# A change to a kernel

A Trainium2 kernel in Tile for eight cores. Each change is traced through the code before it is run; then its result is given, and at the end why.

## The inputs

From the reference program:

~~~python
D_MODEL = 1024
BATCH = 1
SEQ = 256
DEPTH = 2
PLE_DIM = 256
N_HEADS = 16
HEAD_DIM = 64
ATT_DIM = N_HEADS * HEAD_DIM
NSA_KV_HEADS = 4
NSA_KV_DIM = NSA_KV_HEADS * HEAD_DIM
CMP_BLOCK = 32
CMP_STRIDE = 16
CMP_HIDDEN = 256
SEL_BLOCK = 64
SEL_TOPN = 16
WINDOW = 512
NSA_Q_BLOCK = 64
NSA_PROJ = ATT_DIM + 6 * NSA_KV_DIM + 3 * N_HEADS
MOBA_KV_HEADS = 4
MOBA_KV_DIM = MOBA_KV_HEADS * HEAD_DIM
MOBA_BLOCK = 256
MOBA_TOPK = 3
MOBA_Q_BLOCK = 16
N_GROUPS = 4
EXPERTS_PER_GROUP = 8
N_EXPERTS = N_GROUPS * EXPERTS_PER_GROUP
TOPK_IN_GROUP = 2
D_EXPERT = 128
NORM_EPS = 1e-6
FORCED_SCORE = 1e9
kernel_name = 'hybrid_nsa_moba_yoco_hmoe'
~~~

The reference program's inputs, by name, type and shape, before any split over the cores:

~~~text
x: bfloat16 [1, 256, 1024]
p: bfloat16 [2, 1, 256, 256]
ln_mix: bfloat16 [2, 1024]
ln_ffn: bfloat16 [2, 1024]
ln_ple: bfloat16 [2, 1024]
a_w_in: bfloat16 [1, 1024, 2608]
a_q_norm: bfloat16 [1, 64]
a_k_norm: bfloat16 [1, 3, 64]
a_ck_pos: bfloat16 [1, 32, 64]
a_ck_w1: bfloat16 [1, 2048, 256]
a_ck_w2: bfloat16 [1, 256, 64]
a_cv_pos: bfloat16 [1, 32, 64]
a_cv_w1: bfloat16 [1, 2048, 256]
a_cv_w2: bfloat16 [1, 256, 64]
a_w_out: bfloat16 [1, 1024, 1024]
kv_norm: bfloat16 [1024]
w_kv_shared: bfloat16 [1024, 512]
k_norm_shared: bfloat16 [64]
b_w_q: bfloat16 [1, 1024, 1024]
b_q_norm: bfloat16 [1, 64]
b_w_out: bfloat16 [1, 1024, 1024]
moe_w_group: bfloat16 [2, 1024, 4]
moe_b_group: bfloat16 [2, 4]
moe_w_expert: bfloat16 [2, 1024, 32]
moe_b_expert: bfloat16 [2, 32]
moe_w_gate: bfloat16 [2, 32, 1024, 128]
moe_w_up: bfloat16 [2, 32, 1024, 128]
moe_w_down: bfloat16 [2, 32, 128, 1024]
ple_w_proj: bfloat16 [2, 256, 1024]
ple_w_gate: bfloat16 [2, 1024, 1024]
~~~

## The kernel

This version passes the check below. Parts that the changes do not touch are left out, as marked.

~~~python
import numpy as np
import ml_dtypes
import concourse.bass as bass
from concourse import mybir
BF = mybir.dt.bfloat16
F32 = mybir.dt.float32
A = mybir.AluOpType
ACT = mybir.ActivationFunctionType
X = mybir.AxisListType.X
GROUPS = [list(range(8))]
CORES = ("core_a", "core_b", "hbm")
NEG = -1e30
# ... lines 13 to 15 left out
def input_shard_spec():
    moe = (None, CORES, None, None)
# ... lines 18 to 28 left out
def consts():
    k = np.arange(128)
    ident = np.eye(128, dtype=np.float32)
# ... lines 32 to 34 left out
    blk = np.zeros((128, 128))
# ... lines 36 to 45 left out
    kaug = np.zeros((33, 2, 256))
    for b in range(2):
        kaug[b, b] = 1
# ... lines 49 to 52 left out
    kaug = np.concatenate([kaug.reshape(33, 512), kc], axis=1).astype(bf)
    qaug = np.zeros((8, 33, 2, 256), dtype=bf)
    for core in range(8):
        for h in range(2):
            r = SLOPES[core * 2 + h]
            for i in range(3):
                p = np.float32(r).astype(bf)
                qaug[core, 2 + i, h] = p
# ... lines 61 to 65 left out
    return c, kaug, qaug.reshape(8 * 33, 512), sel.reshape(8 * 32, 512)
def kernel(tc, ins, outs):
    nc = tc.nc
    with (
        tc.sbuf_pool(name="sb", bufs=1) as sb,
# ... lines 71 to 77 stand in the diff
        self.sb, self.wk, self.psp = sb, wk, psp
    def T(self, name, shape, dt=BF, tag=None):
        return self.sb.tile(shape, dt, name=name, tag=tag or name)
    def W(self, tag, shape, dt=F32, bufs=2):
        return self.wk.tile(shape, dt, tag=tag, name=tag, bufs=bufs)
    def P(self, shape, dt=F32, big=False):
        if big:
            return self.psp.tile(shape, dt, tag="big", name="big", bufs=2)
        return self.psp.tile(shape, dt, tag="mm", name="mm", bufs=4)
    def mm(self, out, l, r, start, stop):
        self.nc.tensor.matmul(out, l, r, start=start, stop=stop, skip_group_check=True)
    def gather(self, out, in_, **pat):
        tc = self.tc
        with tc.collective(replica_groups=GROUPS, shared_outs=[out], sems=1) as cc:
            inc = cc.remote_dma_broadcast_einops(out, in_, remote_sem=cc.sems[0], **pat)
# ... lines 93 to 120 stand in the diff
        pid = self.pid = nc.partition_id()
        c, kaug, qaug, sel = consts()
        q, q3 = nc.sync, nc.gpsimd
# ... lines 124 to 129 stand in the diff
        self.ident, self.ones, self.blk = call[:, 0:128], call[:, 128:256], call[:, 256:384]
        self.mask, self.maskT = call[:, 384:512], call[:, 512:640]
        self.cmT, self.cm = call[:, 640:896], call[:, 896:928]
# ... lines 133 to 176 stand in the diff
            q.dma_start(out=out, in_=wi[:, bass.ds(c0, n)].rearrange("(k p) f -> p k f", p=128))
        self.wq = T("wq", [128, 8, 128])
        self.wkk = T("wkk", [128, 8, 128])
        self.wcc = T("wcc", [128, 8, 128])
# ... lines 181 to 183 left out
        sect(self.wq[:, :, 0:128], pid * 128, 128)
        self.w1 = []
        for n in ("k", "v"):
            w = T("w1" + n, [128, 8, 256])
            q.dma_start(out=w[:], in_=ins[f"a_c{n}_w1"][0].rearrange("(c p) f -> p c f", p=128))
# ... lines 189 to 198 stand in the diff
            q3.dma_start(out=w[:], in_=ins[f"a_c{n}_w2"][0].rearrange("(c p) f -> p c f", p=128))
            self.w2.append(w)
        self.xo = T("xo", [32, 1024])
        q3.dma_start(out=self.xo[:], in_=ins["x"][0, bass.ds(pid * 32, 32)])
# ... lines 203 to 218 stand in the diff
            self.brow.append(b)
# ... lines 220 to 242 stand in the diff
        src = (self.ins["a_w_out"] if i == 0 else self.ins["b_w_out"])[0].rearrange("(k p) f -> p k f", p=128)
        for k in range(lo, hi):
            self.load(self.wo[i][:, k], src[:, k], gate)
    def load_gu(self, i, lo, hi, gate=None):
        if lo == 0:
            self.wg[i] = self.T(f"wg{i}", [128, 4, 8, 128], tag="wg")
            self.wu[i] = self.T(f"wu{i}", [128, 4, 8, 128], tag="wu")
        for e in range(lo, hi):
            for w, n in ((self.wg[i], "moe_w_gate"), (self.wu[i], "moe_w_up")):
                self.load(w[:, e].rearrange("p (a j) f -> p a (j f)", j=2), self.ins[n][i, e].rearrange("(a p j) f -> p a (j f)", a=4, j=2), gate)
    def load_wd(self, i, gate=None):
        self.wd[i] = self.T(f"wd{i}", [128, 4, 1024], tag="wd")
        for e in range(4):
            self.load(self.wd[i][:, e], self.ins["moe_w_down"][i, e], gate)
    def load_wpp(self, i, gate=None):
        self.wpp[i] = self.T(f"wpp{i}", [128, 2, 1024], tag="wpp")
# ... lines 259 to 261 left out
    def load_wpg(self, i, gate=None):
        self.wpg[i] = self.T(f"wpg{i}", [128, 8, 1024], tag="wpg")
# ... lines 264 to 266 left out
    def load_l1(self, gate=None):
        self.wqb = self.T("wqb", [128, 8, 128])
        self.load(self.wqb[:].rearrange("p (a j) f -> p a (j f)", j=2), self.ins["b_w_q"][0].rearrange("(a p j) f -> p a (j f)", a=4, j=2), gate)
        self.wkb = self.T("wkb", [128, 8, 128])
        g = self.pid // 2
        for lo in (0, 64):
# ... lines 273 to 275 left out
    def rsqrt(self, tag, ps, n, shape):
        l = self.W(tag + "l", shape)
        self.act(l[:], ps, ACT.Ln, bias=self.eps[:shape[0]], scale=1.0 / n)
        r = self.W(tag + "r", shape)
        self.act(r[:], l[:], ACT.Exp, scale=-0.5)
        return r
# ... lines 282 to 288 left out
    def resid(self, name, halves, square=True):
        nc = self.nc
        h = self.T(name, [128, 256], F32)
        sq = self.W("nsq", [128, 256], BF)
        for z, ps in enumerate(halves):
# ... lines 294 to 300 left out
    def sumsq(self, sq):
        ps = self.P([128, 32])
# ... lines 303 to 307 left out
    def layer0_in(self):
# ... lines 309 to 313 left out
        self.xnT = self.T("xnT", [128, 8, 256])
        self.act(junk[:], self.xs[:, 0], ACT.Square, accum_out=ss[:, 0:1])
        nc.vector.scalar_tensor_tensor(out=junk2[:], in0=self.xs[:, 1], scalar=1.0, in1=self.xs[:, 1], op0=A.mult, op1=A.mult, accum_out=ss[:, 1:2])
        for t in range(2):
            r = self.rsqrt("xr", ss[:, t:t + 1], 1024.0, [128, 1])
            nc.vector.tensor_scalar(out=xn[:, t], in0=self.xs[:, t], scalar1=r[:], scalar2=None, op0=A.mult)
            for hf in range(2):
                ps = self.P([128, 4, 128], BF)
# ... lines 322 to 324 left out
                if hf == 0:
                    nc.vector.tensor_tensor(
                        out=self.xnT[:, 0:4, t * 128:(t + 1) * 128], in0=ps[:],
                        in1=self.lmixf[:, 0:4].unsqueeze(2).to_broadcast([128, 4, 128]), op=A.mult)
                else:
                    for k in range(4):
                        self.act(self.xnT[:, 4 + k, t * 128:(t + 1) * 128], ps[:, k], ACT.Copy, scale=self.lmixf[:, 4 + k:5 + k])
    def own_x(self):
        nc = self.nc
        ps = self.P([128, 8, 32], BF)
        for a in range(4):
            for j in range(2):
# ... lines 337 to 351 stand in the diff
        for k in range(8):
            self.mm(psc[:], self.wcc[:, k], self.xnT[:, k], k == 0, k == 7)
        pp = self.P([128, 2, 8], BF)
        self.k2 = []
        for i in range(2):
            t2 = self.T(f"k2{i}", [128, 272])
            lo = 64 * i
            nc.tensor.transpose(pp[:, i], self.pos[i][:], self.ident[0:8, 0:8])
            nc.vector.memset(t2[:, 256:272], 0.0)
            nc.vector.tensor_copy(t2[:, 256:272:2], pp[:, i])
# ... lines 362 to 373 stand in the diff
        nc.vector.memset(self.va[:], 1.0)
        self.gate = self.T("gate", [128, 2, 6], F32)
        for t in range(2):
# ... lines 377 to 383 stand in the diff
        self.act(ge[:], gflat, ACT.Exp, scale=-1.0)
        nc.vector.tensor_scalar(out=ge[:], in0=ge[:], scalar1=1.0, scalar2=None, op0=A.add)
        nc.vector.reciprocal(gflat, ge[:])
    def compress_a(self):
        nc = self.nc
        ph = self.P([128, 4, 17])
        for i in range(2):
# ... lines 391 to 407 stand in the diff
        nc.vector.tensor_tensor(out=z[:], in0=two[:, 0, :, 0:15], in1=two[:, 1, :, 1:16], op=A.add)
        nc.vector.tensor_tensor(out=z[:], in0=z[:], in1=pb[:].unsqueeze(2).to_broadcast([128, 4, 15]), op=A.add)
        u = self.T("cu", [128, 4, 15], F32)
        nc.vector.tensor_tensor(out=u[:], in0=z[:], in1=z[:], op=A.mult)
        nc.vector.tensor_scalar(out=u[:], in0=u[:], scalar1=0.044715, scalar2=1.0, op0=A.mult, op1=A.add)
        nc.vector.tensor_tensor(out=u[:], in0=u[:], in1=z[:], op=A.mult)
        nc.vector.tensor_scalar(out=u[:], in0=u[:], scalar1=-50.0, scalar2=None, op0=A.max)
        self.act(u[:], u[:], ACT.Exp, scale=-2.0 * 0.7978845608028654)
        nc.vector.tensor_scalar(out=u[:], in0=u[:], scalar1=1.0, scalar2=None, op0=A.add)
        nc.vector.reciprocal(u[:], u[:])
        hid = self.T("chid", [128, 4, 15])
        nc.vector.tensor_tensor(out=hid[:], in0=u[:], in1=z[:], op=A.mult)
        pk = self.P([64, 15])
        for hb in range(2):
            self.mm(pk[:], self.w2[0][:, hb], hid[:, hb], hb == 0, hb == 1)
        sq = self.T("csq", [64, 15])
        self.act(sq[:], pk[:], ACT.Square)
        p2 = self.P([64, 15])
        self.mm(p2[:], self.blk[0:64, 0:64], sq[:], True, True)
        r = self.rsqrt("cr", p2[:], 64.0, [64, 15])
        nc.vector.scalar_tensor_tensor(out=self.kcTa[0:64, 0:15], in0=pk[:], scalar=self.hgf[0:64, 2:3], in1=r[:], op0=A.mult, op1=A.mult)
        pv = self.P([15, 64])
        for hb in range(2):
            self.mm(pv[:], hid[:, 2 + hb], self.w2[1][:, hb], hb == 0, hb == 1)
        self.vca = self.T("vca", [15, 65])
        nc.vector.memset(self.vca[:], 1.0)
        nc.vector.tensor_copy(self.vca[:, 0:64], pv[:])
    def set_max(self, qTa, m, row, nb, qt):
        nc = self.nc
        pm = self.P([128, 2, 128], BF)
        for h in range(2):
            nc.tensor.transpose(pm[row:row + nb, h], m[:, h, 0:nb], self.ident)
# ... lines 440 to 445 stand in the diff
            s = self.P([128, 2, nb, nk], big=(n * nk > 512))
            for h in range(2):
                for b in range(nb):
                    self.mm(s[:, h, b], qTa[:, h, qt * 128:qt * 128 + 128], kTa[:, b, 0:nk], True, False)
# ... lines 450 to 458 stand in the diff
            n = 2 * nb
            o = self.T(f"pt{tag}{kt}", [128, 2, nb, nq])
            s = self.P([128, 2, nb, nq], big=(n * nq > 512))
            for h in range(2):
                for b in range(nb):
                    self.mm(s[:, h, b], kTa[:, b, kt * 128:kt * 128 + 128], qTa[:, h, kt * 128:256], True, False)
                    self.mm(s[:, h, b, 0:128], self.ident, self.maskT, False, True)
                if n * nq > 512:
                    self.act(o[:, h], s[:, h], ACT.Exp)
            if n * nq <= 512:
# ... lines 469 to 478 stand in the diff
            for h in range(2):
                self.mm(sc[:, qt, h, 0:15], self.qTa[:, h, qt * 128:qt * 128 + 128], self.kcTa[:, 0:15], True, False)
                self.mm(sc[:, qt, h, 0:15], self.ident, self.cm[:, qt * 16:qt * 16 + 15], False, True)
        mc = self.W("mc", [128, 2, 2], F32)
# ... lines 483 to 543 stand in the diff
        halves = []
        for z in range(2):
            ps = self.P([128, 4, 32])
            for q in range(4):
                a, j = 2 * z + q // 2, q % 2
                for r in range(8):
                    self.mm(ps[:, q], self.wo[i][:, r, a * 256 + j:a * 256 + 256:2], oall[:, r], r == 0, r == 7)
            halves.append(ps[:].rearrange("p a b -> p (a b)"))
        self.resid(f"hm{i}", halves)
    def mulr(self, out, a, r):
        return self.nc.vector.tensor_tensor(out=out.rearrange("p (k t) -> p k t", k=8), in0=a.rearrange("p (k t) -> p k t", k=8),
                                     in1=r[:].unsqueeze(1).to_broadcast([128, 8, 32]), op=A.mult)
    def moe_in(self, i):
        nc = self.nc
        h = self.h
# ... lines 559 to 565 stand in the diff
        self.gather(xall[:].rearrange("p r k t -> p r (k t)"), hi[:], repeat="R p f -> S p R f")
        self.xall = xall
        xf = self.W("xff", [128, 256])
        self.mulr(xf[:], hg[:], r)
        lo = self.W("xlo", [128, 256], BF)
        nc.vector.tensor_tensor(out=lo[:], in0=xf[:], in1=hi[:], op=A.subtract)
        pr = self.P([32, 36])
        for k in range(8):
            self.mm(pr[:], hi[:, 32 * k:32 * k + 32], self.wr[i][:, k], k == 0, False)
# ... lines 575 to 607 left out
        call = self.T(f"cwall{i}", [32, 8, 32])
        self.gather(call[:], cwT[:], repeat="R p f -> S p R f")
        self.call = call
    def moe_gu(self, i, e):
        nc = self.nc
        xall = self.xall
        gu = self.P([128, 2, 256])
        for z, w in ((0, self.wg[i]), (1, self.wu[i])):
            for k in range(8):
                self.mm(gu[:, z].rearrange("p (r t) -> p r t", r=8), w[:, e, k], xall[:, :, k], k == 0, k == 7)
        t = self.W("mt", [128, 256])
        self.act(t[:], gu[:, 0], ACT.Tanh, scale=0.5)
        s = self.W("ms", [128, 256])
        nc.vector.scalar_tensor_tensor(out=s[:], in0=t[:], scalar=1.0, in1=gu[:, 0], op0=A.add, op1=A.mult)
        sv = self.T(f"ms2{i}{e}", [128, 256], tag=f"ms2{e}")
        nc.vector.tensor_tensor(out=sv[:], in0=s[:], in1=gu[:, 1], op=A.mult)
        return sv
    def moe_cb(self, i):
        cb = self.T(f"cb{i}", [128, 4, 256], tag="cb")
        for z in range(2):
            pc = self.P([128, 2, 256])
            for e in range(2):
                self.mm(pc[:, e], self.sel[:, 2 * z + e], self.call[:].rearrange("p r t -> p (r t)"), True, True)
            self.act(cb[:, 2 * z:2 * z + 2], pc[:], ACT.Copy)
        self.cb = cb
        self.y2 = [self.P([128, 4, 256], big=True) for _ in range(2)]
    def moe_down(self, i, e, sv):
        hd = self.T(f"hid{i}{e}", [128, 256], tag=f"hid{e}")
        self.nc.vector.tensor_tensor(out=hd[:], in0=sv[:], in1=self.cb[:, e], op=A.mult)
# ... lines 637 to 655 stand in the diff
            for q in range(2):
                o = y[:, :, 4 * z + 2 * q:4 * z + 2 * q + 2].rearrange("p r k t -> p k r t")
                src = self.y2[z][:, 2 * q:2 * q + 2].rearrange("p k (r t) -> p k r t", r=8)
                if q == 0:
                    self.ev_y = nc.vector.tensor_copy(o, src)
                else:
                    self.act(o, src, ACT.Copy)
        self.gather(yall[:], y[:].rearrange("p s k t -> p s (k t)"), rearrange="R p S f -> S p R f")
        self.yall = yall
    def moe_out(self, i):
        halves = []
        for z in range(2):
            ps = self.P([128, 128])
# ... lines 669 to 672 left out
    def ple_pre(self, i):
        nc = self.nc
        pt = self.P([128, 2, 32], BF)
# ... lines 676 to 679 left out
        ps = self.P([128, 8, 32])
        for a in range(4):
            for j in range(2):
                for k in range(2):
                    self.mm(ps[:, 2 * a + j], self.wpp[i][:, k, a * 256 + j:a * 256 + 256:2], pT[:, k], k == 0, k == 1)
        pp = self.T(f"pp{i}", [128, 256], F32)
        nc.vector.tensor_scalar(out=pp[:], in0=ps[:].rearrange("p a b -> p (a b)"), scalar1=0.5, scalar2=None, op0=A.mult)
        return pp
    def ple(self, i, pp):
        nc = self.nc
        h = self.h
# ... lines 691 to 697 stand in the diff
        sq = self.W("nsq", [128, 256], BF)
        for z in range(2):
            sl = slice(128 * z, 128 * z + 128)
            ps = self.P([128, 4, 32])
            for q in range(4):
                a, j = 2 * z + q // 2, q % 2
                for k in range(8):
                    self.mm(ps[:, q], self.wpg[i][:, k, a * 256 + j:a * 256 + 256:2], xp[:, 32 * k:32 * k + 32], k == 0, k == 7)
            t = self.W("pt", [128, 128])
            self.act(t[:], ps[:].rearrange("p a b -> p (a b)"), ACT.Tanh, scale=0.5)
            u = self.W("pu", [128, 128])
            nc.vector.scalar_tensor_tensor(out=u[:], in0=t[:], scalar=1.0, in1=pp[:, sl], op0=A.add, op1=A.mult)
            nc.vector.tensor_tensor(out=h3[:, sl], in0=u[:], in1=h[:, sl], op=A.add)
            if i == 0:
                nc.vector.tensor_tensor(out=sq[:, sl], in0=h3[:, sl], in1=h3[:, sl], op=A.mult)
        self.h = h3
        if i == 0:
            self.load_table("natural_log_exp_and_others")
# ... lines 716 to 721 stand in the diff
    def layer1_proj(self):
        nc = self.nc
        r = self.norm()
        hn = self.T("hn1", [128, 256])
# ... lines 726 to 748 stand in the diff
        for k in range(8):
            nc.tensor.transpose(ps[:, k], self.h[:, 32 * k:32 * k + 32], self.ident)
        nat = self.T("nat", [32, 4, 128, 2], tag="xn")
        for j in range(2):
            src = ps[:].rearrange("t (a j) p -> t a j p", j=2)[:, :, j]
            if j == 0:
                nc.vector.tensor_copy(nat[:, :, :, j], src)
            else:
                self.act(nat[:, :, :, j], src, ACT.Copy)
        fin = self.T("fin", [32, 8, 1024], tag="wo0")
        self.gather(fin[:], nat[:].rearrange("t a p j -> t (a p j)"), repeat="R p f -> S p R f")
# ... lines 760 to 780 stand in the diff
        self.load_wpp(0, self.ev_cw)
        self.load_wpg(0)
        self.moe(0)
# ... lines 784 to 795 stand in the diff
        self.moe_in(1)
        self.load_gu(1, 2, 4, self.ev_hi)
        self.load_wd(1)
        self.load_wpp(1, self.ev_cw)
        self.load_wpg(1)
        self.moe(1)
        pp1 = self.ple_pre(1)
        self.moe_out(1)
        self.ple(1, pp1)
        self.final()
~~~

## The check

Each version is built for the chip and then run in the instruction-level simulator with its race detector on. The run must end, and the outputs must be finite and agree with the reference within bounds. A version can fail by a data race, a semaphore race, a deadlock, NaN or inf, wrong values, a read of memory that it has not written, or a refusal by the build. The simulator fills memory that was never written with NaN and refuses most reads of bytes that still belong to an earlier tile. Tile gives a tile its slot at its first write; tiles of one tag take their slots in the order in which the code first writes them, while other ready work may be reordered; a deadlock over slots is found when the kernel is built.

## Change 1, to the kernel above

~~~diff
--- before.py
+++ after.py
@@ -71,7 +71,8 @@
         tc.sbuf_pool(name="wk", bufs=3) as wk,
         tc.psum_pool(name="ps", bufs=1) as psp,
     ):
-        Body(tc, nc, ins, outs, sb, wk, psp).run()
+        with tc.manual_schedule():
+            Body(tc, nc, ins, outs, sb, wk, psp).run()
 class Body:
     def __init__(self, tc, nc, ins, outs, sb, wk, psp):
         self.tc, self.nc, self.ins, self.outs = tc, nc, ins, outs
@@ -93,28 +94,19 @@
             cc.wait_inc(cc.sems[0], inc, acquire=[out])
     def act(self, out, in_, func, **kw):
         i = self.nc.scalar.activation(out, in_, func, **kw)
-        if func in (ACT.Ln, ACT.Tanh):
-            self.after(i, self.table, False)
-            self.users.append(i)
-        self.last_act = i
         return i
-    def after(self, a, b, sync=True):
+    def after(self, a, b):
         if a is None or b is None:
             return
-        c = mybir.DependencyClass.Sync if sync else mybir.DependencyClass.NoSync
-        self.tc.add_manual_dep(a.ins, b.ins.name, mybir.DependencyInfo(c, mybir.DependencyReason.DATA), reason="order")
-    def load_table(self, name, after=()):
-        t = self.nc.scalar.preload_act_table_set(name)
-        for u in list(self.users) + list(after):
-            self.after(t, u, False)
-        self.table, self.users = t, []
+        self.tc.add_manual_dep(a.ins, b.ins.name, mybir.DependencyInfo(mybir.DependencyClass.Sync, mybir.DependencyReason.DATA), reason="order")
+    def load_table(self, name):
+        self.nc.scalar.preload_act_table_set(name)
     def load(self, out, in_, gate=None):
         d = self.nc.sync.dma_start(out=out, in_=in_)
         self.after(d, gate)
         return d
     def setup(self):
         nc, ins, T = self.nc, self.ins, self.T
-        self.table, self.users, self.last_act = None, [], None
         self.load_table("natural_log_exp_and_others")
         warm = T("warm", [128, 512])
         nc.vector.memset(warm[:], 0.0)
@@ -124,6 +116,8 @@
         self.xs = T("xs", [128, 2, 1024])
         for t in range(2):
             q.dma_start(out=self.xs[:, t], in_=ins["x"][0, t * 128:(t + 1) * 128])
+        gl = self.gl = T("gl", [8, 128])
+        q.dma_start(out=gl[:], in_=ins["ln_mix"][0].rearrange("(k p) -> k p", p=128))
         cd = nc.inline_tensor(c, name="c_all")
         call = T("call", [128, c.shape[1]])
         q.dma_start(out=call[:, 0:384], in_=cd[:, 0:384])
@@ -133,44 +127,31 @@
         pw = self.P([128, 512])
         for _ in range(24):
             self.mm(pw[:], warm[:, 0:128], warm[:], True, True)
-        def slow(out, in_, eng=q3):
-            return eng.dma_start(out=out, in_=in_, allow_slow_non_contiguous=True)
-        gr = T("gr", [45, 256])
-        nc.vector.memset(gr[:], 1.0)
         row = lambda ap: ap.rearrange("(o d) -> o d", o=1)
-        q3.dma_start(out=gr[37:45, 0:128], in_=ins["ln_mix"][0].rearrange("(k p) -> k p", p=128))
-        q3.dma_start(out=gr[0:8], in_=ins["ln_mix"].rearrange("l (a f) -> (l a) f", a=4))
-        for i in range(2):
-            q3.dma_start(out=gr[32:33, 64 * i:64 * i + 64], in_=row(ins["a_q_norm"][0]))
-        q3.dma_start(out=gr[33:34, 0:128], in_=ins["a_k_norm"][:, 1:3].rearrange("o l d -> o (l d)"))
+        self.qTa = T("qTa", [97, 2, 256])
+        qd = nc.inline_tensor(qaug, name="c_qaug")
+        q3.dma_start(out=self.qTa[64:97].rearrange("p a b -> p (a b)"), in_=qd[bass.ds(pid * 33, 33), :])
+        kTc = T("kTc", [97, 528])
+        kd = nc.inline_tensor(kaug, name="c_kaug")
+        q3.dma_start(out=kTc[64:97], in_=kd[:, :])
+        self.kTa = kTc[:, 0:512].rearrange("p (a b) -> p a b", a=2)
+        self.kcTa = kTc[:, 512:528]
+        gh = self.gh = T("gh", [6, 128])
+        q3.dma_start(out=gh[0:1, 0:64], in_=row(ins["a_q_norm"][0]))
+        q3.dma_start(out=gh[1:4, 0:64], in_=ins["a_k_norm"][0])
+        q3.dma_start(out=gh[4:5, 0:64], in_=row(ins["b_q_norm"][0]))
+        q3.dma_start(out=gh[5:6, 0:64], in_=row(ins["k_norm_shared"]))
         self.pos = []
         for n in ("k", "v"):
             p = T("pos" + n, [8, 128])
             q3.dma_start(out=p[:], in_=ins[f"a_c{n}_pos"][0].rearrange("(c l) d -> c (l d)", l=2))
             self.pos.append(p)
-        q3.dma_start(out=gr[34:35, 0:64], in_=row(ins["a_k_norm"][0, 0]))
-        q3.dma_start(out=gr[35:36, 0:64], in_=row(ins["b_q_norm"][0]))
-        q3.dma_start(out=gr[35:36, 64:128], in_=row(ins["b_q_norm"][0]))
-        q3.dma_start(out=gr[36:37, 0:64], in_=row(ins["k_norm_shared"]))
-        q3.dma_start(out=gr[8:16], in_=ins["ln_ffn"].rearrange("l (a f) -> (l a) f", a=4))
-        q3.dma_start(out=gr[16:24], in_=ins["ln_ple"].rearrange("l (a f) -> (l a) f", a=4))
-        q3.dma_start(out=gr[24:28], in_=ins["kv_norm"].rearrange("(a f) -> a f", a=4))
         self.eps = T("eps", [128, 1], F32)
         nc.vector.memset(self.eps[:], EPS)
         self.onesf = T("onesf", [1, 32])
         nc.vector.memset(self.onesf[:], 1.0)
-        self.qTa = T("qTa", [97, 2, 256])
-        qd = nc.inline_tensor(qaug, name="c_qaug")
-        q3.dma_start(out=self.qTa[64:97].rearrange("p a b -> p (a b)"), in_=qd[bass.ds(pid * 33, 33), :])
-        self.kTa = T("kTa", [97, 2, 256])
-        self.kcTa = T("kcTa", [97, 16])
-        kd = nc.inline_tensor(kaug, name="c_kaug")
-        q3.dma_start(out=self.kTa[64:97].rearrange("p a b -> p (a b)"), in_=kd[:, 0:512])
-        q3.dma_start(out=self.kcTa[64:97], in_=kd[:, 512:528])
         self.qTb = T("qTb", [97, 2, 256])
         self.kTb = T("kTb", [97, 1, 256])
-        nc.gpsimd.tensor_copy(self.qTb[64:97], self.qTa[64:97])
-        nc.gpsimd.tensor_copy(self.kTb[64:97], self.kTa[64:97, 0:1])
         wi = ins["a_w_in"][0]
         g = pid // 2
         def sect(out, c0, n):
@@ -189,10 +170,10 @@
             self.w1.append(w)
         sect(self.wkk[:, :, 0:64], 1024 + 512 + g * 64, 64)
         sect(self.wkk[:, :, 64:128], 1024 + 1024 + g * 64, 64)
+        q.dma_start(out=call[:, 384:928], in_=cd[:, 384:928])
         sect(self.wv[:, :, 0:64], 1024 + 768 + g * 64, 64)
         sect(self.wv[:, :, 64:128], 1024 + 1280 + g * 64, 64)
         sect(self.wv[:, :, 128:134], 2560 + pid * 6, 6)
-        q.dma_start(out=call[:, 384:928], in_=cd[:, 384:928])
         self.w2 = []
         for n in ("k", "v"):
             w = T("w2" + n, [128, 2, 64])
@@ -203,16 +184,23 @@
         sd = nc.inline_tensor(sel, name="c_sel")
         self.sel = T("sel", [32, 4, 128])
         q3.dma_start(out=self.sel[:].rearrange("p a b -> p (a b)"), in_=sd[bass.ds(pid * 32, 32), :])
-        self.wr, self.brow, self.po = [], [], []
+        self.gr = T("gr", [28, 256])
+        q3.dma_start(out=self.gr[8:16], in_=ins["ln_ffn"].rearrange("l (a f) -> (l a) f", a=4))
+        q3.dma_start(out=self.gr[16:24], in_=ins["ln_ple"].rearrange("l (a f) -> (l a) f", a=4))
+        q3.dma_start(out=self.gr[24:28], in_=ins["kv_norm"].rearrange("(a f) -> a f", a=4))
+        q3.dma_start(out=self.gr[0:8], in_=ins["ln_mix"].rearrange("l (a f) -> (l a) f", a=4))
+        self.wr, self.brow, self.po, self.wre = [], [], [], []
+        self.wo, self.wg, self.wu, self.wd, self.wpg, self.wpp = {}, {}, {}, {}, {}, {}
+    def small_loads(self):
+        nc, ins, T, q3 = self.nc, self.ins, self.T, self.nc.gpsimd
+        def slow(out, in_):
+            return q3.dma_start(out=out, in_=in_, allow_slow_non_contiguous=True)
         for i in range(2):
             wge = T(f"wge{i}", [128, 8, 4])
             wee = T(f"wee{i}", [128, 8, 32])
             slow(wge[:].rearrange("p (a j) f -> p a (j f)", j=2), ins["moe_w_group"][i].rearrange("(a p j) f -> p a (j f)", a=4, j=2))
             slow(wee[:].rearrange("p (a j) f -> p a (j f)", j=2), ins["moe_w_expert"][i].rearrange("(a p j) f -> p a (j f)", a=4, j=2))
-            w = T(f"wr{i}", [128, 8, 36])
-            nc.gpsimd.tensor_copy(w[:, :, 0:4], wge[:])
-            nc.gpsimd.tensor_copy(w[:, :, 4:36], wee[:])
-            self.wr.append(w)
+            self.wre.append((wge, wee))
             b = T(f"br{i}", [1, 36])
             q3.dma_start(out=b[:, 0:4], in_=ins["moe_b_group"][i:i + 1])
             q3.dma_start(out=b[:, 4:36], in_=ins["moe_b_expert"][i:i + 1])
@@ -220,23 +208,41 @@
             p = T(f"po{i}", [32, 256])
             q3.dma_start(out=p[:], in_=ins["p"][i, 0])
             self.po.append(p)
-        self.wo, self.wg, self.wu, self.wd, self.wpg, self.wpp = {}, {}, {}, {}, {}, {}
-        self.gr = gr
-    def gains(self):
+    def router_w(self):
+        for i in range(2):
+            w = self.T(f"wr{i}", [128, 8, 36])
+            self.nc.gpsimd.tensor_copy(w[:, :, 0:4], self.wre[i][0][:])
+            self.nc.gpsimd.tensor_copy(w[:, :, 4:36], self.wre[i][1][:])
+            self.wr.append(w)
+    def gain_mix(self):
+        nc = self.nc
+        pg = self.P([128, 8], BF)
+        nc.tensor.transpose(pg[:], self.gl[:], self.ident[0:8, 0:8])
+        self.lmixf = self.T("lmixf", [128, 8], F32)
+        nc.vector.tensor_copy(self.lmixf[:], pg[:])
+    def gain_heads(self):
+        nc = self.nc
+        nc.vector.tensor_copy(self.gh[:, 64:128], self.gh[:, 0:64])
+        ph = self.P([128, 6], BF)
+        nc.tensor.transpose(ph[:], self.gh[:], self.ident[0:6, 0:6])
+        f = self.hgf = self.T("hgf", [128, 6], F32)
+        nc.vector.tensor_copy(f[0:64, 1:2], ph[0:64, 2:3])
+        nc.vector.tensor_copy(f[64:128, 1:2], ph[64:128, 3:4])
+        nc.vector.tensor_copy(f[:, 2:3], ph[:, 1:2])
+        nc.vector.tensor_copy(f[:, 4:5], ph[:, 5:6])
+        nc.vector.tensor_scalar(out=f[:, 0:1], in0=ph[:, 0:1], scalar1=0.125, scalar2=None, op0=A.mult)
+        nc.vector.tensor_scalar(out=f[:, 3:4], in0=ph[:, 4:5], scalar1=0.125, scalar2=None, op0=A.mult)
+    def gain_rows(self):
         nc = self.nc
         pg = self.P([128, 2, 28], BF)
         for j in range(2):
             nc.tensor.transpose(pg[:, j], self.gr[0:28, j:256:2], self.ident[0:28, 0:28])
-        self.gf = self.T("gf", [128, 28, 2], F32)
-        nc.vector.tensor_copy(self.gf[:], pg[:].rearrange("p j v -> p v j"))
-        self.gf = self.gf[:].rearrange("p v j -> p (v j)")
-        ph = self.P([128, 45], BF)
-        nc.tensor.transpose(ph[:], self.gr[:, 0:128], self.ident[0:45, 0:45])
-        self.hgf = self.T("hgf", [128, 13], F32)
-        nc.vector.tensor_copy(self.hgf[:], ph[:, 32:45])
-        self.lmixf = self.hgf[:, 5:13]
-        for i in (0, 3):
-            nc.vector.tensor_scalar(out=self.hgf[:, i:i + 1], in0=self.hgf[:, i:i + 1], scalar1=0.125, scalar2=None, op0=A.mult)
+        gf = self.T("gf", [128, 28, 2], F32)
+        nc.vector.tensor_copy(gf[:], pg[:].rearrange("p j v -> p v j"))
+        self.gf = gf[:].rearrange("p v j -> p (v j)")
+    def copy_aug(self):
+        self.nc.gpsimd.tensor_copy(self.qTb[64:97], self.qTa[64:97])
+        self.nc.gpsimd.tensor_copy(self.kTb[64:97], self.kTa[64:97, 0:1])
     def load_wo(self, i, lo, hi, gate=None):
         if lo == 0:
             self.wo[i] = self.T(f"wo{i}", [128, 8, 1024])
@@ -337,15 +343,22 @@
                 nc.tensor.transpose(ps[:, 2 * a + j], self.xo[:, a * 256 + j:a * 256 + 256:2], self.ident[0:32, 0:32])
         self.h = self.T("h0", [128, 256], F32)
         nc.vector.tensor_copy(self.h[:], ps[:].rearrange("p a b -> p (a b)"))
-    def qk_norm(self, ps, nparts, outs):
-        nc = self.nc
+    def proj(self, w, x):
+        ps = self.P([128, 256])
+        for k in range(8):
+            o, r = (ps[:].rearrange("p (r t) -> p r t", r=8), x[:, :, k]) if len(x.shape) == 4 else (ps[:], x[:, k])
+            self.mm(o, w[:, k], r, k == 0, k == 7)
+        return ps
+    def qk_sq(self, ps, n):
         sq = self.W("hsq", [128, 256], BF)
-        self.act(sq[:nparts], ps[:nparts], ACT.Square)
+        self.act(sq[:n], ps[:n], ACT.Square)
         p2 = self.P([128, 256])
-        self.mm(p2[:nparts], self.blk[:nparts, :nparts], sq[:nparts], True, True)
-        r = self.rsqrt("hr", p2[:nparts], 64.0, [nparts, 256])
+        self.mm(p2[:n], self.blk[:n, :n], sq[:n], True, True)
+        return p2
+    def qk_out(self, ps, p2, n, outs):
+        r = self.rsqrt("hr", p2[:n], 64.0, [n, 256])
         for lo, gcol, out in outs:
-            nc.vector.scalar_tensor_tensor(out=out, in0=ps[lo:lo + 64], scalar=self.hgf[lo:lo + 64, gcol:gcol + 1], in1=r[lo:lo + 64], op0=A.mult, op1=A.mult)
+            self.nc.vector.scalar_tensor_tensor(out=out, in0=ps[lo:lo + 64], scalar=self.hgf[lo:lo + 64, gcol:gcol + 1], in1=r[lo:lo + 64], op0=A.mult, op1=A.mult)
     def proj_c(self):
         nc = self.nc
         psc = self.P([128, 256])
@@ -362,12 +375,6 @@
             nc.vector.tensor_copy(t2[0:64, 0:256], psc[lo:lo + 64])
             self.act(t2[64:128, 0:255], psc[lo:lo + 64, 1:256], ACT.Copy)
             self.k2.append(t2)
-    def proj_qk(self):
-        for w, gc, dst in ((self.wq, 0, self.qTa), (self.wkk, 1, self.kTa)):
-            ps = self.P([128, 256])
-            for k in range(8):
-                self.mm(ps[:], w[:, k], self.xnT[:, k], k == 0, k == 7)
-            self.qk_norm(ps, 128, [(0, gc, dst[0:64, 0]), (64, gc, dst[0:64, 1])])
     def proj_v(self):
         nc = self.nc
         self.va = self.T("va", [128, 2, 2, 65])
@@ -377,7 +384,7 @@
             psv = self.P([128, 134])
             for k in range(8):
                 self.mm(psv[:], self.xnT[:, k, t * 128:t * 128 + 128], self.wv[:, k], k == 0, k == 7)
-            self.act(self.va[:, t, :, 0:64], psv[:, 0:128].rearrange("p (b d) -> p b d", b=2), ACT.Copy)
+            nc.vector.tensor_copy(self.va[:, t, :, 0:64], psv[:, 0:128].rearrange("p (b d) -> p b d", b=2))
             nc.vector.tensor_scalar(out=self.gate[:, t], in0=psv[:, 128:134], scalar1=-80.0, scalar2=None, op0=A.max)
         ge = self.T("ge", [128, 12], F32)
         gflat = self.gate[:].rearrange("p a b -> p (a b)")
@@ -391,17 +398,20 @@
             for hb in range(2):
                 for c in range(8):
                     self.mm(ph[:, 2 * i + hb], self.w1[i][:, c, hb * 128:hb * 128 + 128], self.k2[i][:, 2 * c:2 * c + 257:16], c == 0, c == 7)
-        hx = self.T("hx", [128, 68], F32)
+        hx = self.hx = self.T("hx", [128, 68], F32)
         self.ev_hx = nc.vector.tensor_copy(hx[:], ph[:].rearrange("p a b -> p (a b)"))
+    def compress_ag(self):
+        hx = self.hx
         hall = self.T("hall", [128, 8, 68], F32)
         self.gather(hall[:], hx[:], repeat="R p f -> S p R f")
         self.hall = hall
+    def compress_two(self):
+        g2 = (self.pid // 2) * 2
+        self.two = self.T("two", [128, 2, 4, 17], F32)
+        self.nc.gpsimd.tensor_copy(self.two[:].rearrange("p r a b -> p r (a b)"), self.hall[:, bass.ds(g2, 2), :])
     def compress_b(self):
         nc = self.nc
-        pid, hall = self.pid, self.hall
-        g2 = (pid // 2) * 2
-        two = self.T("two", [128, 2, 4, 17], F32)
-        nc.gpsimd.tensor_copy(two[:].rearrange("p r a b -> p r (a b)"), hall[:, bass.ds(g2, 2), :])
+        two = self.two
         pb = self.T("pb", [128, 4], F32)
         nc.vector.tensor_tensor(out=pb[:], in0=two[:, 0, :, 16], in1=two[:, 1, :, 16], op=A.add)
         z = self.T("cz", [128, 4, 15], F32)
@@ -440,6 +450,7 @@
         nc.vector.tensor_copy(qTa[row:row + nb, :, qt * 128:qt * 128 + 128], pm[row:row + nb])
     def scores(self, qTa, kTa, nb):
         nc = self.nc
+        ms = []
         for qt in range(2):
             nk = 128 * (qt + 1)
             n = 2 * nb
@@ -450,9 +461,10 @@
                     self.mm(s[:, h, b, qt * 128:nk], self.ident, self.mask, False, True)
             m = self.W("m", [128, 2, nb], BF)
             nc.vector.tensor_reduce(out=m[:], in_=s[:], axis=X, op=A.max, negate=True)
-            self.set_max(qTa, m, 64, nb, qt)
+            ms.append(m)
+        for qt in range(2):
+            self.set_max(qTa, ms[qt], 64, nb, qt)
     def probs(self, qTa, kTa, nb, tag):
-        nc = self.nc
         pt = []
         for kt in range(2):
             nq = 256 - 128 * kt
@@ -469,10 +481,30 @@
                 self.act(o[:], s[:], ACT.Exp)
             pt.append(o)
         return pt
+    def pv(self, pt, va, nb, qt):
+        po = self.P([128, 2, nb, 65])
+        for h in range(2):
+            for b in range(nb):
+                if qt == 0:
+                    self.mm(po[:, h, b], pt[0][:, h, b, 0:128], va[:, 0, b], True, True)
+                else:
+                    self.mm(po[:, h, b], pt[0][:, h, b, 128:256], va[:, 0, b], True, False)
+                    self.mm(po[:, h, b], pt[1][:, h, b], va[:, 1, b], False, True)
+        return po
+    def attn0_pv(self, pt):
+        self.po_sw = [self.pv(pt, self.va, 2, qt) for qt in range(2)]
     def attn0_sw(self):
-        self.scores(self.qTa, self.kTa, 2)
-        return self.probs(self.qTa, self.kTa, 2, "a")
-    def attn0(self, pt):
+        nc = self.nc
+        ts = self.ts = self.T("tsum", [128, 2, 2, 64], F32)
+        for qt in range(2):
+            po = self.po_sw[qt]
+            co = self.W("cosw", [128, 2, 2])
+            nc.vector.reciprocal(co[:], po[:, :, :, 64])
+            nc.vector.tensor_tensor(out=co[:], in0=co[:], in1=self.gate[:, qt].rearrange("p (h b) -> p h b", h=2)[:, :, 1:3], op=A.mult)
+            t4 = self.W("t4", [128, 2, 2, 64])
+            nc.vector.tensor_tensor(out=t4[:], in0=po[:, :, :, 0:64], in1=co[:].unsqueeze(3).to_broadcast([128, 2, 2, 64]), op=A.mult)
+            nc.vector.tensor_tensor(out=ts[:, qt], in0=t4[:, :, 0], in1=t4[:, :, 1], op=A.add)
+    def attn0_cmp(self):
         nc = self.nc
         sc = self.P([128, 2, 2, 16])
         for qt in range(2):
@@ -483,61 +515,49 @@
         nc.vector.tensor_reduce(out=mc[:], in_=sc[:, :, :, 0:15], axis=X, op=A.max)
         mcb = self.W("mcb", [128, 2, 2, 1], BF)
         nc.vector.tensor_scalar(out=mcb[:, :, :, 0], in0=mc[:], scalar1=-1e20, scalar2=-1.0, op0=A.max, op1=A.mult)
+        pm = self.P([128, 2, 2, 128], BF)
         for qt in range(2):
-            self.set_max(self.qTa, mcb[:, qt], 96, 1, qt)
+            for h in range(2):
+                nc.tensor.transpose(pm[96:97, h, qt], mcb[:, qt, h], self.ident)
+        nc.vector.tensor_copy(self.qTa[96:97].rearrange("p h f -> p (h f)"), pm[96:97].rearrange("p h q f -> p (h q f)"))
         ptc = self.T("ptc", [15, 2, 256])
         s = self.P([15, 2, 256])
         for h in range(2):
             self.mm(s[:, h], self.kcTa[:, 0:15], self.qTa[:, h], True, False)
             self.mm(s[:, h], self.ident[:, 0:15], self.cmT, False, True)
         self.act(ptc[:], s[:], ACT.Exp)
-        oT = self.T("oT0", [128, 256])
+        po = self.P([128, 2, 2, 65])
         for qt in range(2):
-            po = self.P([128, 2, 3, 65])
             for h in range(2):
-                for b in range(2):
-                    if qt == 0:
-                        self.mm(po[:, h, 1 + b], pt[0][:, h, b, 0:128], self.va[:, 0, b], True, True)
-                    else:
-                        self.mm(po[:, h, 1 + b], pt[0][:, h, b, 128:256], self.va[:, 0, b], True, False)
-                        self.mm(po[:, h, 1 + b], pt[1][:, h, b], self.va[:, 1, b], False, True)
-                self.mm(po[:, h, 0], ptc[:, h, qt * 128:qt * 128 + 128], self.vca[:], True, True)
-            co = self.W("co", [128, 2, 3])
-            nc.vector.tensor_scalar(out=co[:], in0=po[:, :, :, 64], scalar1=1e-30, scalar2=None, op0=A.max)
-            nc.vector.reciprocal(co[:], co[:])
-            nc.vector.tensor_tensor(out=co[:], in0=co[:], in1=self.gate[:, qt].rearrange("p (h b) -> p h b", h=2), op=A.mult)
-            o = self.W("o", [128, 2, 64], BF)
-            for h in range(2):
-                t = self.W("ot", [128, 64])
-                nc.vector.tensor_scalar(out=t[:], in0=po[:, h, 1, 0:64], scalar1=co[:, h, 1:2], scalar2=None, op0=A.mult)
-                nc.vector.scalar_tensor_tensor(out=t[:], in0=po[:, h, 2, 0:64], scalar=co[:, h, 2:3], in1=t[:], op0=A.mult, op1=A.add)
-                nc.vector.scalar_tensor_tensor(out=o[:, h], in0=po[:, h, 0, 0:64], scalar=co[:, h, 0:1], in1=t[:], op0=A.mult, op1=A.add)
-            pt_ = self.P([128, 128], BF)
-            nc.tensor.transpose(pt_[:], o[:].rearrange("p a b -> p (a b)"), self.ident)
-            self.ev_o = self.act(oT[:, qt * 128:qt * 128 + 128], pt_[:], ACT.Copy)
+                self.mm(po[:, qt, h], ptc[:, h, qt * 128:qt * 128 + 128], self.vca[:], True, True)
+        co = self.W("co", [128, 2, 2])
+        nc.vector.tensor_scalar(out=co[:], in0=po[:, :, :, 64], scalar1=1e-30, scalar2=None, op0=A.max)
+        nc.vector.reciprocal(co[:], co[:])
+        nc.vector.tensor_tensor(out=co[:], in0=co[:], in1=self.gate[:].rearrange("p q (h b) -> p q h b", h=2)[:, :, :, 0], op=A.mult)
+        t4 = self.W("t4", [128, 2, 2, 64])
+        nc.vector.tensor_tensor(out=t4[:], in0=po[:, :, :, 0:64], in1=co[:].unsqueeze(3).to_broadcast([128, 2, 2, 64]), op=A.mult)
+        o = self.W("o", [128, 2, 128], BF)
+        nc.vector.tensor_tensor(out=o[:].rearrange("p q (h d) -> p q h d", h=2), in0=t4[:], in1=self.ts[:], op=A.add)
+        return self.o_T(o, 0)
+    def o_T(self, o, i):
+        oT = self.T(f"oT{i}", [128, 256])
+        pt_ = self.P([128, 2, 128], BF)
+        for qt in range(2):
+            self.nc.tensor.transpose(pt_[:, qt], o[:, qt], self.ident)
+        self.ev_o = self.act(oT[:], pt_[:].rearrange("p a b -> p (a b)"), ACT.Copy)
         return oT
     def attn1(self):
         nc = self.nc
         self.scores(self.qTb, self.kTb, 1)
+        self.layer1_v()
         pt = self.probs(self.qTb, self.kTb, 1, "b")
-        oT = self.T("oT1", [128, 256])
+        o = self.W("o", [128, 2, 128], BF)
         for qt in range(2):
-            po = self.P([128, 2, 65])
-            for h in range(2):
-                if qt == 0:
-                    self.mm(po[:, h], pt[0][:, h, 0, 0:128], self.vb[:, 0], True, True)
-                else:
-                    self.mm(po[:, h], pt[0][:, h, 0, 128:256], self.vb[:, 0], True, False)
-                    self.mm(po[:, h], pt[1][:, h, 0], self.vb[:, 1], False, True)
+            po = self.pv(pt, self.vb, 1, qt)[:, :, 0]
             co = self.W("co1", [128, 2])
             nc.vector.reciprocal(co[:], po[:, :, 64])
-            o = self.W("o", [128, 2, 64], BF)
-            for h in range(2):
-                nc.vector.tensor_scalar(out=o[:, h], in0=po[:, h, 0:64], scalar1=co[:, h:h + 1], scalar2=None, op0=A.mult)
-            pt_ = self.P([128, 128], BF)
-            nc.tensor.transpose(pt_[:], o[:].rearrange("p a b -> p (a b)"), self.ident)
-            self.ev_o = self.act(oT[:, qt * 128:qt * 128 + 128], pt_[:], ACT.Copy)
-        return oT
+            nc.vector.tensor_tensor(out=o[:, qt].rearrange("p (h d) -> p h d", h=2), in0=po[:, :, 0:64], in1=co[:].unsqueeze(2).to_broadcast([128, 2, 64]), op=A.mult)
+        return self.o_T(o, 1)
     def attn_out(self, i, oT):
         oall = self.T(f"oall{i}", [128, 8, 32])
         self.gather(oall[:], oT[:].rearrange("p (s f) -> p s f", s=8), rearrange="R p S f -> S p R f")
@@ -559,7 +579,7 @@
         hg = self.W("hgain", [128, 256])
         nc.vector.tensor_tensor(out=hg[:], in0=h[:], in1=self.gffn[i], op=A.mult)
         r = self.norm()
-        self.load_table("exp_and_others", [self.last_act])
+        self.load_table("exp_and_others")
         hi = self.T(f"hi{i}", [128, 256])
         self.ev_hi = self.mulr(hi[:], hg[:], r)
         xall = self.T(f"xf{i}", [128, 8, 8, 32], tag="xf")
@@ -637,19 +657,16 @@
         for k in range(8):
             a, j = k // 2, k % 2
             self.mm(self.y2[k // 4][:, k % 4], self.wd[i][:, e, a * 256 + j:a * 256 + 256:2], hd[:], e == 0 and j == 0, e == 3)
-    def moe(self, i, mid=None):
-        nc = self.nc
-        sv = {0: self.moe_gu(i, 0), 1: self.moe_gu(i, 1)}
+    def moe(self, i):
+        nc = self.nc
+        sv = [self.moe_gu(i, e) for e in range(3)]
         self.moe_cb(i)
-        self.moe_down(i, 0, sv[0])
-        sv[2] = self.moe_gu(i, 2)
-        self.moe_down(i, 1, sv[1])
-        sv[3] = self.moe_gu(i, 3)
+        for e in range(2):
+            self.moe_down(i, e, sv[e])
+        sv.append(self.moe_gu(i, 3))
         self.load_table("natural_log_exp_and_others")
-        self.moe_down(i, 2, sv[2])
-        if mid:
-            mid()
-        self.moe_down(i, 3, sv[3])
+        for e in range(2, 4):
+            self.moe_down(i, e, sv[e])
         y = self.T(f"y{i}", [128, 8, 8, 32], tag="y")
         yall = self.T(f"yall{i}", [128, 8, 256], tag="yall")
         for z in range(2):
@@ -691,7 +708,7 @@
         hg = self.W("hgain", [128, 256])
         nc.vector.tensor_tensor(out=hg[:], in0=h[:], in1=self.gple[i], op=A.mult)
         r = self.norm()
-        self.load_table("exp_and_others", [self.last_act])
+        self.load_table("exp_and_others")
         xp = self.W("xp", [128, 256], BF)
         self.mulr(xp[:], hg[:], r)
         h3 = self.T(f"hp{i}", [128, 256], F32 if i == 0 else BF)
@@ -716,6 +733,8 @@
             self.sumsq(sq)
     def layer1_pre(self):
         nc = self.nc
+        self.vb = self.T("vb", [128, 2, 1, 65])
+        nc.vector.memset(self.vb[:], 1.0)
         for w, g0 in ((self.wqb, 8), (self.wkb, 48)):
             n = w.shape[2]
             nc.vector.tensor_tensor(out=w[:], in0=w[:], in1=self.gf[:, g0:g0 + 8].unsqueeze(2).to_broadcast([128, 8, n]), op=A.mult)
@@ -726,23 +745,22 @@
         self.ev_hn = self.mulr(hn[:], self.h[:], r)
         xall = self.T("xm1", [128, 8, 8, 32], tag="xf")
         self.gather(xall[:].rearrange("p r k t -> p r (k t)"), hn[:], repeat="R p f -> S p R f")
-        psq = self.P([128, 256])
-        v3 = lambda p: p.rearrange("p (r t) -> p r t", r=8)
-        for k in range(8):
-            self.mm(v3(psq[:]), self.wqb[:, k], xall[:, :, k], k == 0, k == 7)
-        self.qk_norm(psq, 128, [(0, 3, self.qTb[0:64, 0]), (64, 3, self.qTb[0:64, 1])])
-        psk = self.P([128, 256])
-        for k in range(8):
-            self.mm(v3(psk[:]), self.wkb[:, k], xall[:, :, k], k == 0, k == 7)
-        self.qk_norm(psk, 64, [(0, 4, self.kTb[0:64, 0])])
-        self.vb = self.T("vb", [128, 2, 65])
-        nc.vector.memset(self.vb[:], 1.0)
-        vT = self.T("vT", [128, 256])
-        self.act(vT[64:128], psk[64:128], ACT.Copy)
+        self.load_wo(1, 2, 8, self.ev_hn)
+        self.load_gu(1, 0, 1)
+        psq = self.proj(self.wqb, xall)
+        psk = self.proj(self.wkb, xall)
+        q2 = self.qk_sq(psq, 128)
+        k2 = self.qk_sq(psk, 64)
+        self.qk_out(psq, q2, 128, [(0, 3, self.qTb[0:64, 0]), (64, 3, self.qTb[0:64, 1])])
+        self.qk_out(psk, k2, 64, [(0, 4, self.kTb[0:64, 0])])
+        self.vT = self.T("vT", [128, 256])
+        self.act(self.vT[64:128], psk[64:128], ACT.Copy)
+    def layer1_v(self):
+        nc = self.nc
         pv = self.P([128, 2, 64], BF)
         for t in range(2):
-            nc.tensor.transpose(pv[:, t], vT[64:128, t * 128:t * 128 + 128], self.ident[64:128, 64:128])
-        nc.vector.tensor_copy(self.vb[:, :, 0:64], pv[:])
+            nc.tensor.transpose(pv[:, t], self.vT[64:128, t * 128:t * 128 + 128], self.ident[64:128, 64:128])
+        nc.vector.tensor_copy(self.vb[:, :, 0, 0:64], pv[:])
     def final(self):
         nc = self.nc
         ps = self.P([32, 8, 128], BF)
@@ -760,21 +778,36 @@
         nc.sync.dma_start(out=self.outs[0][0].rearrange("(r t) d -> t r d", r=8), in_=fin[:])
     def run(self):
         self.setup()
-        self.gains()
+        self.gain_mix()
         self.layer0_in()
         self.proj_c()
+        psq = self.proj(self.wq, self.xnT)
+        q2 = self.qk_sq(psq, 128)
+        self.gain_heads()
+        self.qk_out(psq, q2, 128, [(0, 0, self.qTa[0:64, 0]), (64, 0, self.qTa[0:64, 1])])
+        self.compress_a()
         self.load_wo(0, 0, 2)
-        self.proj_qk()
-        self.compress_a()
+        self.compress_ag()
+        self.small_loads()
+        psk = self.proj(self.wkk, self.xnT)
+        k2 = self.qk_sq(psk, 128)
+        self.qk_out(psk, k2, 128, [(0, 1, self.kTa[0:64, 0]), (64, 1, self.kTa[0:64, 1])])
         self.load_wo(0, 2, 8, self.ev_hx)
         self.load_gu(0, 0, 2)
+        self.scores(self.qTa, self.kTa, 2)
         self.proj_v()
+        pt = self.probs(self.qTa, self.kTa, 2, "a")
+        self.compress_two()
+        self.copy_aug()
+        self.router_w()
+        self.attn0_pv(pt)
+        self.compress_b()
+        self.attn0_sw()
+        oT = self.attn0_cmp()
         self.own_x()
-        pt = self.attn0_sw()
-        self.compress_b()
-        oT = self.attn0(pt)
+        self.gain_rows()
+        self.load_gu(0, 2, 4, self.ev_o)
         self.prep_norm()
-        self.load_gu(0, 2, 4, self.ev_o)
         self.attn_out(0, oT)
         self.moe_in(0)
         self.load_wd(0, self.ev_hi)
@@ -784,12 +817,10 @@
         pp0 = self.ple_pre(0)
         self.load_l1(self.ev_y)
         self.load_wo(1, 0, 2)
+        self.layer1_pre()
         self.moe_out(0)
-        self.layer1_pre()
         self.ple(0, pp0)
         self.layer1_proj()
-        self.load_wo(1, 2, 8, self.ev_hn)
-        self.load_gu(1, 0, 1)
         oT = self.attn1()
         self.load_gu(1, 1, 2, self.ev_o)
         self.attn_out(1, oT)
~~~

### Trace

1. Hunks in order.
- `tc.manual_schedule()` wraps the run; `after` becomes always Sync; the table-order bookkeeping goes.
- setup: `gl` is new, `gr` shrinks to [28, 256], `gh` [6, 128] is new, `kTc` [97, 528] holds `kTa` and `kcTa`, and the `qTb`/`kTb` fills leave setup.
- `small_loads`, `router_w`, `gain_mix`, `gain_heads`, `gain_rows` and `copy_aug` are split out.
- `proj`, `qk_sq` and `qk_out` replace `qk_norm` and `proj_qk`; `proj_v` evacuates on VectorE.
- compress is split into `compress_a`, `_ag`, `_two` and `_b`.
- `scores` defers `set_max`; `pv`, `attn0_pv`, `attn0_cmp` and `o_T` are new, and `attn0_sw` has a new body.
- `attn1` calls `layer1_v`; `vb` gains an axis and moves to `layer1_pre`.
- `moe` is reordered; `layer1_proj` holds four PSUM tiles; `run` is reordered.

2. PSUM space and slots, tag "mm" with 4 buffers and tag "big" with 2. A big tile is 4 KiB, two banks, so 2·2 + 4·1 = 8 banks. In `layer1_proj` the tiles `psq`, `psk`, `q2`, `k2` are live together: exactly 4. The first release comes from `qk_out(psq, q2, ...)`, which asks for no PSUM tile. It fits.

3. Does `compress_b` run out of slots? `attn0_pv` leaves two tiles in `po_sw`. Then `pk` and `p2` make four. `pv` is the fifth, but `pk` is last read by the `scalar_tensor_tensor` into `kcTa` and `p2` by the Ln, both ahead of the `pv` matmuls in program order. Slots come from a free pool, so `pv` takes one of those. In `attn0_sw` both `po_sw` tiles are released before `attn0_cmp` asks for `sc`, `pm`, `s`, `po`. Closed by the free slot of `p2`.

4. Other slot counts. At layer 0 `psq`, `q2` and the `ph` of `gain_heads` make three. `scores` uses one mm (4·128 = 512) and one big (4·256 = 1024), then `pm` twice. `ms` holds two tiles of tag "m", which has bufs=2. `moe` issues four `moe_gu`, each `gu` released within its own call, with `y2` holding both big slots until the copies out. In layer 1, n = 2 and nq = 256 give 512, so no big tile is asked for. No cycle appears.

5. New operands. `gh` columns 0:64 come from four DMAs covering rows 0, 1–3, 4, 5; columns 64:128 come from the VectorE copy. The transpose then reads only written bytes. Column 5 of `hgf` is never written, but the columns read are 0 to 4. `ph` has 6 columns and `pg` has 8, both even counts, which satisfies the pairing the Trainium skill (PSUM page) gives for 2-byte transposes. GpSimd touches only SBUF in `router_w`, `compress_two` and `copy_aug`.

6. `attn0_cmp` transposes into `pm[96:97, h, qt]` and reads back only row 96. 128 bf16 elements per run is even. The order h, qt matches `qTa[96:97]` viewed as (h f). `mcb[:, qt, h]` is [128, 1]. Indices agree.

7. `vb` [128, 2, 1, 65]: the memset covers everything, and `layer1_v` writes `[:, :, 0, 0:64]`. `pv(pt, self.vb, 1, qt)` reads `va[:, 0, 0]`, and column 64 is the ones column. `layer1_v` precedes `probs` and the PV matmuls. Each `vT` half read was written by the ACT copy of `psk[64:128]`. Fine.

8. Table order. Tanh in `moe_gu(i, 3)` precedes the `natural_log_exp_and_others` load in the code, and `ple` loads `exp_and_others` after `norm()`. With program order on ScalarE the order that the removed dependencies gave is kept.

9. `copy_aug`. What does it copy, and when? The passing setup ran `tensor_copy(self.qTb[64:97], self.qTa[64:97])` right after the load of `qaug`. There, rows 0 and 1 of `qaug` are zero: it starts from `np.zeros` and the visible assignments go to `2 + i`. In the new `run` the order is `scores(self.qTa, ...)`, `proj_v`, `probs`, `compress_two`, `copy_aug`. `scores` has by then executed `set_max(qTa, ms[qt], 64, nb, qt)`, whose copy writes `qTa[64:66]` for both query halves. Dependency tracking makes the copy wait for those writes. So `qTb` row 64 receives the negated layer-0 maximum of branch 0, call it −M0(q), and row 65 that of branch 1. Row 96 is still the constant, since `attn0_cmp` follows.

10. Is the stale row neutralised? `kTb` is `kTa[64:97, 0:1]`; `kaug[b, b] = 1` gives row 64 = 1 and row 65 = 0 for b = 0. Row 65 therefore vanishes, but row 64 does not. In `attn1`, `scores(self.qTb, self.kTb, 1)` multiplies all 97 rows, so s = s1 − M0(q). The negated reduce gives m = −(M1 − M0). `set_max` with nb = 1 then overwrites row 64 with m, and the −M0 is gone. `probs` computes exp(s1 − M1 + M0). The peak exponent is M0(q) instead of 0.

11. Does the normalisation cancel it? Algebraically yes: `reciprocal(co, po[:, :, 64])` divides by a sum carrying the same e^M0. It holds only while e^M0 stays in fp32 range, so the size of M0 decides. Rows 2 to 4 of `qaug` carry the bf16 pieces of `SLOPES[core * 2 + h]`, constant over queries; rows 2 to 4 of `kaug` must then carry a key position (lines 49 to 52 and the slope table are left out). No visible row subtracts the query position, so the row maximum is what removes slope·q.

12. Size with the usual slopes for 16 heads, the first being 2^-0.5 ≈ 0.707: with positions 0 to 255, M0 at q = 255 is about 180 plus the q·k term, and e^180 exceeds fp32. With positions shifted to end at 0, M0 at q = 0 is about −180, the exponentials and the sum become 0, and the reciprocal is inf. Centred positions give about ±90, still past e^88.7 with any positive q·k. Each of these gives inf/inf or 0·inf in `o` on core 0. With small slopes the shift would cancel and values would stay right; that depends on the left-out table.

13. Remaining places. `compress_two` reads `hall` after the gather. `small_loads` fills `wre` before `router_w`. `gain_rows` precedes `prep_norm` and `layer1_pre`. `load_gu(0, 2, 4, self.ev_o)` follows the assignment of `ev_o` in `o_T`; `load_wo(1, 2, 8, self.ev_hn)` follows `ev_hn`. `load_l1(self.ev_y)` precedes `layer1_pre`, so `wqb` is loaded before it is scaled. No wait loops back.

14. Weighing. Slot counts, operands and first writers hold, so the build should succeed. The one fault found is the moved `copy_aug`, which hands layer 1 a stale maximum in row 64, present during `scores` and replaced before `probs`. The shift cancels algebraically but not in fp32 range once slope·position reaches about ±90. The forecast is inf and then NaN in layer 1's attention; the main doubt is the hidden slopes and positions.

Verdict before the run: it produces NaN or inf (chance of passing: 22 in 100).

### Result

The version produced NaN or inf.

~~~text
concourse.bass_interp.WorkerFailure: Worker process crashed during simulation: 1 (exit code 1), 2 (exit code 1)
Worker 1 raised bass_rust.NonfiniteError: dt.float32@mm_1195_set:[[512, 128], [1, 512]]_acted has 182 nonfinite elements, 0.2777099609375%
(The other workers' errors are in this exception's `raised`, and on stderr.)
~~~

## Trying a fix

Step 9 found this fault. Worker 1's 182 nonfinite elements in `mm_1195`, 512 fp32 columns wide and activated, fit `probs` of layer 1, `kt` 0, overflowing as step 11 warns. `copy_aug` must precede `scores(self.qTa, ...)`, as the passing setup's copy preceded every maximum.

~~~diff
--- before.py
+++ after.py
@@ -795,9 +795,9 @@
         self.load_wo(0, 2, 8, self.ev_hx)
         self.load_gu(0, 0, 2)
+        self.copy_aug()
         self.scores(self.qTa, self.kTa, 2)
         self.proj_v()
         pt = self.probs(self.qTa, self.kTa, 2, "a")
         self.compress_two()
-        self.copy_aug()
         self.router_w()
         self.attn0_pv(pt)
~~~

`qTb[64:97]` now receives the loaded `qaug` rows before `set_max` rewrites any of them, so layer 1 starts from zero maxima. The writes of `set_max` wait for the Pool copy, whose data come from two constant loads, and nothing ahead of it on Pool waits for `set_max`, so no cycle arises. No tile or slot is added. The remaining risk is a second fault beyond layer 1's exponentials, such as a race or wrong values that the first error hid. Chance of passing: 82 in 100.

The patched version passed the check.

The run confirms that copying before `scores` writes `qTa` is enough for every check; it was not run on a chip. The patch cures the fault and keeps the rest of the change. In layer 0 the writes of `set_max` to `qTa` now wait for the Pool copy into `qTb`, which stands behind the DMAs of `small_loads` in Pool's program order. That layer 1 "starts from zero maxima" leans on left-out `qaug` lines.

## Why change 1 failed

A copy that is meant to take a tile's constant rows must stand in the program before the code that rewrites those rows in place. Dependency tracking orders the copy after the writes that precede it in the program, so a late copy faithfully takes the new contents. Before the change the copy stood in `setup`, ahead of any `scores`. The fault is in the data, not in the checker: the stale maximum would reach `probs` on a chip as well; what the exponential returns there past fp32 range was not run. Layer 0's `kt` = 1 tile and `pc` in `moe_cb` also have the reported size, so the layer-1 tile follows from the code and the passing run, not from the message alone.

The trace in hindsight. Steps 9 and 10 decided it and hold. Step 12 follows the values as far as inf/inf or 0·inf in `o` on core 0; the run stopped earlier, at nonfinite values in an activation's output. The message does not say which cores its workers are. The slopes and positions were a guess at left-out lines, and step 9's zero rows lean partly on them too. Given this cause, nonfinite values already at the exponential mean that M0 was large and positive. The patched version moved only `copy_aug` and passed, so no second fault was hidden behind it.

To carry over. When a copy of a tile's constant rows moves later in a kernel that writes those same rows in place, check what the source holds at the new point, and whether the destination's reader still cancels it within fp32 range.
